# A change to a kernel

A Trainium2 kernel in Tile. Each change is traced through the code before it is run; then its result is given, and at the end why.

## The inputs

From the reference program:

~~~python
D_MODEL = 1024
BATCH = 1
SEQ = 1024
DEPTH = 2
N_MIXERS = 2
N_A_LAYERS = (DEPTH + 1) // 2
N_B_LAYERS = DEPTH // 2
CHUNK = 128
GATE_WIDTH = D_MODEL
GATE_GROUPS = 8
GATE_GROUP_DIM = GATE_WIDTH // GATE_GROUPS
WINDOW_DILATIONS = ((128, 1), (512, 4), (2048, 16))
N_DIL_GROUPS = len(WINDOW_DILATIONS)
ATT_HEADS = 8
HEAD_DIM = 64
ATT_WIDTH = ATT_HEADS * HEAD_DIM
N_BUCKETS = 32
MAX_EXACT = N_BUCKETS // 2
REL_MAX_DISTANCE = max(w for w, _ in WINDOW_DILATIONS)
D_FF = 4 * D_MODEL
EPS = 1e-6
NEG_INF = -1e30
kernel_name = "interleaved_gmlp_dilated_attention_trunk"
_drawn_inputs = setup_inputs
def setup_inputs(seed: int = 0) -> dict:
    key = jax.random.key(seed)
    ks = jax.random.split(key, 16)
    f32 = jnp.float32
    nrm = lambda k, shape, s: jax.random.normal(k, shape, f32) * s
    qkv_cols = 3 * N_DIL_GROUPS * ATT_HEADS * HEAD_DIM
    return {
        "x": jax.random.normal(ks[0], (BATCH, SEQ, D_MODEL), f32),
        "mix_norm_g": 1.0 + nrm(ks[1], (DEPTH, D_MODEL), 0.05),
        "mlp_norm_g": 1.0 + nrm(ks[2], (DEPTH, D_MODEL), 0.05),
        "final_norm_g": 1.0 + nrm(ks[3], (D_MODEL,), 0.05),
        "a_w_in": nrm(ks[4], (N_A_LAYERS, D_MODEL, 2 * GATE_WIDTH), D_MODEL ** -0.5),
        "a_ln_g": 1.0 + nrm(ks[5], (N_A_LAYERS, GATE_WIDTH), 0.05),
        "a_ln_b": nrm(ks[6], (N_A_LAYERS, GATE_WIDTH), 0.02),
        "a_w_s": nrm(ks[7], (N_A_LAYERS, GATE_GROUPS, CHUNK, CHUNK), CHUNK ** -0.5),
        "a_b_s": 1.0 + nrm(ks[8], (N_A_LAYERS, GATE_GROUPS, CHUNK), 0.1),
        "a_w_out": nrm(ks[9], (N_A_LAYERS, GATE_WIDTH, D_MODEL), GATE_WIDTH ** -0.5),
        "b_w_qkv": nrm(ks[10], (N_B_LAYERS, D_MODEL, qkv_cols), D_MODEL ** -0.5),
        "b_w_out": nrm(ks[11], (N_B_LAYERS, ATT_WIDTH, D_MODEL), ATT_WIDTH ** -0.5),
        "rel_bias": nrm(ks[12], (N_BUCKETS, N_DIL_GROUPS * ATT_HEADS), 0.5),
        "w_up": nrm(ks[13], (DEPTH, D_MODEL, D_FF), D_MODEL ** -0.5),
        "w_down": nrm(ks[14], (DEPTH, D_FF, D_MODEL), D_FF ** -0.5),
    }
def setup_inputs(seed=0):
    import zlib
    import numpy as np
    out = dict(_drawn_inputs(seed))
    spreads = {}
    factors = {'a_ln_g': 2.7, 'a_ln_b': 6.621}
    for name, (base, spread) in spreads.items():
        noise = np.random.default_rng([zlib.crc32(name.encode()), seed]).standard_normal(out[name].shape)
        drawn = base * np.exp(spread * noise) if base else spread * noise
        out[name] = __import__('jax').numpy.asarray(drawn.astype(out[name].dtype))
    for name, factor in factors.items():
        out[name] = (out[name] * factor).astype(out[name].dtype)
    return out
~~~

## The kernel

This version passes the check below. Parts that the changes do not touch are left out, as marked.

~~~python
from contextlib import ExitStack, nullcontext
from itertools import chain
import numpy as np
import concourse.bass as bass
import concourse.tile as tile
from concourse import mybir
from concourse._compat import with_exitstack
from concourse.masks import make_identity
F32 = mybir.dt.float32
F32R = mybir.dt.float32r
AF = mybir.ActivationFunctionType
ALU = mybir.AluOpType
PSUM = bass.MemoryType.PSUM
DRAM = bass.MemoryType.DRAM
P = 128
D = 1024
S = 1024
HALF = 512
KT = D // P
EPS = 1e-6
NEG = 1e30
BIG = 3.0e38
DIL = (1, 4, 16)
VEC = 384
def half(s):
    return slice(s * HALF, (s + 1) * HALF)
def blk(b, n=1):
    return slice(b * P, (b + n) * P)
class Event:
    def __init__(self):
        self.t = None
class Flow:
    def __init__(self):
        self.t, self.side = 0.0, []
    def add(self, gen, after=0.0):
        self.side.append([gen, (None, self.t + after)])
    def pe(self, ns):
        self.t += ns
    def ready(self, s):
        ev, at = s[1]
        if ev is None:
            return at
        return None if ev.t is None else ev.t + at
    def step(self, s):
        try:
            w = next(s[0])
            s[1] = (w[0], w[1]) if isinstance(w, tuple) else (None, self.t + w)
        except StopIteration:
            self.side.remove(s)
    def pump(self):
        while True:
            for s in self.side:
                at = self.ready(s)
                if at is not None and at <= self.t:
                    self.step(s)
                    break
            else:
                return
    def run(self, ns):
        self.t += ns
        self.pump()
    def until(self, there):
        while not there():
            at = [a for a in (self.ready(s) for s in self.side) if a is not None]
            self.t = max(self.t, min(at))
            self.pump()
    def drain(self):
        while self.side:
            at = [a for a in (self.ready(s) for s in self.side) if a is not None]
            self.t = max(self.t, min(at))
            self.pump()
ORDER = (1, 2, 0)
COL = 0.422
TRANSPOSE = 115.0
PRIO = 60
WARM = 11
MMB = 3
OPEN = 5
WHOLE = 6
FIRST = 6
LATER = (2, 4, 6)
CALM = (1600.0, 1600.0, 1200.0, 1600.0)
PREPARED = ((1, 2, 3, 4, 5, 6), (7,))
APART = 11
BESIDE = (8, 9, 10)
STEPS = (5, 3)
ROOTS = ((0, 7, 0, 1, 0), (1, 7, 0, 1, 2))
GATE, ROWS, RB, SPREAD = 6, 10000, 5, 10000
NARROW = 68
ASIDE = {768: (4,)}
EARLY = 4
PACE = (1700.0, 1800.0, 3000.0)
LAT = dict(sum=2600.0, rms=2600.0, tile=1600.0, gate=8500.0, soft=5500.0, turn=4200.0, fe=1300.0, v=2000.0, qk=4200.0, merge=2600.0, out=700.0, fex=3.0, ve=1600.0, vd=6000.0, ex=18000.0, ones=900.0)
@with_exitstack
def trunk(ctx: ExitStack, tc: tile.TileContext, xT, w_u, w_v, w_o, w_s, b_s, w_qkv, w_vt, w_bo, rel,
# ... lines 96 to 98 left out
    const = ctx.enter_context(tc.tile_pool(name="const", bufs=1))
    slots = ctx.enter_context(tc.tile_pool(name="slots", bufs=37))
    wpool = ctx.enter_context(tc.tile_pool(name="wpool", bufs=8))
    tpool = ctx.enter_context(tc.tile_pool(name="tpool", bufs=13))
    small = ctx.enter_context(tc.tile_pool(name="small", bufs=3))
    psm = ctx.enter_context(tc.tile_pool(name="psm", bufs=MMB, space=PSUM))
    psa = ctx.enter_context(tc.tile_pool(name="psa", bufs=8 - MMB, space=PSUM))
    dram = ctx.enter_context(tc.tile_pool(name="dram", bufs=2, space=DRAM))
    ctx.enter_context(tc.manual_schedule(engines={mybir.EngineType.PE}))
    def temp():
        return tpool.tile([P, HALF], F32, tag="t", name="t")
    def spare():
        return tpool.tile([P, HALF], F32, tag="b", name="b", bufs=2)
    def rtemp():
        return tpool.tile([P, HALF], F32R, tag="t", name="tr")
    def slot(shape=(P, S), dtype=F32, name="s"):
        return slots.tile(list(shape), dtype, tag="s", name=name)
    class Pair:
        def __init__(self, t):
            self.t = t
            self.hi, self.lo = t if isinstance(t, tuple) else (t[:, 0, :], t[:, 1, :])
        def split(self, src, engine=None):
            n = src.shape[1]
            split(self.hi[:, 0:n], self.lo[:, 0:n], src, engine)
            return self
        def both(self):
            return self.hi, self.lo
    def pair(name="y"):
        return Pair(slot((P, 2, HALF), F32R, name))
    def wpair(name="wp"):
        return Pair(wpool.tile([P, 2, HALF], F32R, tag="w", name=name))
    def raw():
        return tpool.tile([P, HALF], F32, tag="r", name="r", bufs=4)
    def load(src, t=None):
        src, n = src if isinstance(src, list) else [src], 0
        t = raw() if t is None else t
        for x in src:
            nc.sync.dma_start(t[:, n:n + x.shape[1]], x)
            n += x.shape[1]
        return t[:, 0:n]
    def mm_bank():
        return psm.tile([P, HALF], F32, tag="mm", name="mm")
    def at_bank():
        return psa.tile([P, HALF], F32, tag="at", name="at")
    def matmul(out, lhsT, rhs, passes=1, **kw):
        nc.tensor.matmul(out, lhsT, rhs, **kw)
        n = 1
        for d in rhs.shape[1:]:
            n *= d
        flow.pe(max(n, 64) * COL * passes)
    def transpose(out, src):
        nc.tensor.transpose(out, src, ident)
        flow.pe(TRANSPOSE)
    vec = const.tile([P, 7, KT], F32, name="vec")
    nc.scalar.dma_start(vec, vecs)
    ident = const.tile([P, P], F32, name="ident")
    make_identity(nc, ident)
    ones = const.tile([P, P], F32, name="ones")
    nc.vector.memset(ones, 1.0)
    scalars = small.tile([P, 2], F32, name="scalars", bufs=1)
    eps, warm = scalars[:, 0:1], scalars[:, 1:2]
    nc.vector.memset(eps, EPS)
    power = small.tile([P, 4], F32, name="power", bufs=1)
# ... lines 162 to 164 left out
    idle = psa.tile([P, HALF], F32, tag="at", name="idle")
    for _ in range(WARM):
        nc.tensor.matmul(idle[:, 0:P], ones, ones, start=True, stop=True)
    def split(hi, lo, src, engine=None):
        return (nc.scalar.activation(hi, src, AF.Copy).ins,
                (engine or nc.vector).tensor_tensor(lo, src, hi.bitcast(F32), op=ALU.subtract).ins)
    def weight(src, own=None):
        lo = wpool.tile([P, D], F32R, tag="w", name="wlo")
        hi = wpool.tile([P, D], F32R, tag="w", name="whi")
        for i in range(2):
            split(hi[:, half(i)], lo[:, half(i)], load(src[:, half(i)], own and own()))
        return hi, lo
    def mm(bank, w, cols, x, ks=None):
        hi, lo = w
        n = len(cols)
        for k in range(n) if ks is None else ks:
            c = cols[k]
            flow.until(lambda: len(x) > k)
            matmul(bank, hi[:, c], x[k][0], start=(k == 0), stop=False)
            matmul(bank, hi[:, c], x[k][1], start=False, stop=False)
            matmul(bank, lo[:, c], x[k][0], start=False, stop=(k == n - 1))
            flow.pump()
    KCOLS = [blk(k) for k in range(KT)]
    roots = []
    def rsqrt(src, scale, out=None, power_of=True):
        n = src.shape[1]
        if power_of:
            v = small.tile([P, n], F32, tag="rv", name="rv")
            nc.vector.tensor_scalar(v, src, scale, EPS, op0=ALU.mult, op1=ALU.add)
            q = small.tile([P, n], F32, tag="rq", name="rq") if out is None else out
            roots.append(nc.gpsimd.tensor_tensor(q, v, power[:, 0:n], op=ALU.pow).ins)
            return q
        sd = small.tile([P, n], F32, tag="sd", name="sd")
        nc.scalar.activation(sd, src, AF.Sqrt, bias=eps, scale=scale)
        v = small.tile([P, n], F32, tag="rv", name="rv")
        nc.vector.tensor_scalar(v, src, scale, EPS, op0=ALU.mult, op1=ALU.add)
        r = small.tile([P, n], F32, tag="rr", name="rr")
        nc.vector.reciprocal(r, sd)
        a = small.tile([P, n], F32, tag="ra", name="ra")
        nc.vector.tensor_tensor(a, r, v, op=ALU.mult)
        nc.vector.scalar_tensor_tensor(a, a, -0.5, r, op0=ALU.mult, op1=ALU.mult)
        q = small.tile([P, n], F32, tag="rq", name="rq") if out is None else out
        nc.vector.scalar_tensor_tensor(q, a, 1.5, r, op0=ALU.add, op1=ALU.mult)
        return q
    class Square:
        def __init__(self, cols, first=(0,)):
            self.cols, self.acc, self.first, self.begun = cols, None, first, False
            self.n = cols.stop - cols.start
# ... lines 213 to 226 left out
        def total(self):
            x = self.parts.pop(0)
            last = not self.parts
            if not self.begun:
                self.ps = at_bank()
            for b in range(self.n // P):
                matmul(self.ps[:, b:b + 1], x[:, blk(b)], ones[:, 0:1], passes=2, start=not self.begun, stop=last,
                       skip_group_check=True)
                self.begun = True
        def sums(self):
            while len(self.parts) > 1:
                self.total()
                yield LAT["ones"] if self.n == HALF else 0
            self.total()
        def rms(self, out=None, power_of=False):
            with tc.high_priority(offset=PRIO):
                return rsqrt(self.ps[:, 0:self.n // P], 1.0 / D, out, power_of)
    def spread(r):
        pb = at_bank()
        for b in range(r.shape[1]):
            transpose(pb[:, blk(b)], r[:, b:b + 1].to_broadcast([P, P]))
        return pb
    def normed(sq, gi, out):
        yield from sq.sums()
        r = sq.rms()
        yield LAT["rms"]
        pb = spread(r)
        for k in range(KT):
            t = temp()
            nc.vector.scalar_tensor_tensor(t, h[k][:, sq.cols], vec[:, gi, k:k + 1], pb, op0=ALU.mult, op1=ALU.mult)
            hi, lo = pair().both()
            split(hi, lo, t)
            yield LAT["tile"]
            out.append((hi, lo))
    def start_norm(sq, gi):
        out = []
        flow.add(normed(sq, gi, out), LAT["sum"])
        return out
    def add_h(o, cols, ps):
        x = h[o][:, cols]
        nc.vector.tensor_tensor(x, x, ps, op=ALU.add)
    def both(w, cols, ys, out):
        for s in range(2):
            b = mm_bank()
            mm(b, w, cols, ys[s])
            out(s, b)
    SEVEN = (1, 5, 7, 6, 2, 3, 4)
    def three(bank, w, c, x, start, stop, own=slice(0, HALF), **kw):
        matmul(bank, w.hi[:, c], x.hi[:, own], start=start, stop=False, **kw)
        matmul(bank, w.hi[:, c], x.lo[:, own], start=False, stop=False, **kw)
        matmul(bank, w.lo[:, c], x.hi[:, own], start=False, stop=stop, **kw)
    def product(bank, w, xs, more=False):
        for k, x in enumerate(xs):
            three(bank, w, blk(k), x, not more and k == 0, k == len(xs) - 1, skip_group_check=True)
            flow.pump()
    class Weights:
        def __init__(self, src, own=None, place=None, order=(5, 6, 2, 7, 3)):
            self.own, self.place, self.order = own or raw, place or wpair, order
            self.w = {}
            self.r = {ij: load(src(*ij), self.own()) for ij in ((1, 0), (1, 1), (0, 0), (0, 1))}
        def __getitem__(self, p):
            return self.w[p]
        def split(self, p, src):
            self.w[p] = self.place().split(src)
# ... lines 291 to 305 left out
    def ahead(w):
        it = w.steps() if w else iter(())
        return lambda: next(it, None)
    def plain(layer, q):
        w = {}
        for j in range(2):
            for i in range(2):
                w[i, j] = wpair().split(load(w_up[layer, q, i, j]))
        return w
    class Terms:
        def __init__(self):
            self.blocks = {(j, s): [] for j in range(2) for s in range(2)}
            self.t = {1: self.blocks[0, 0], 2: self.blocks[1, 0], 3: self.blocks[1, 1], 4: [], 5: [], 6: [], 7: []}
            self.kept = []
            self.there = [Event() for _ in range(4)]
# ... lines 321 to 391 left out
        def rest(self, n=3):
            for k, x in enumerate(self.kept):
                self.t[7].append(pair("t3").split(x[:, 0, :]))
                if k < n:
                    self.t[4].append(pair("t4").split(x[:, 1, :]))
        def last(self):
            t4 = temp()
            nc.gpsimd.tensor_copy(t4, self.kept[3][:, 1, :])
            return lambda: self.t[4].append(pair("t4").split(t4))
    def start_terms(sq, s, gi, terms):
        flow.add((terms.second if s else terms.first)(sq, gi), LAT["sum"])
    wd = {(i, p): dram.tile([P, 2, HALF], F32, name=f"wd{i}_{p}", bufs=1) for i in (*sum(PREPARED, BESIDE), APART) for p in SEVEN}
    def prepare(unit_list, pace):
        tt = nc.vector.tensor_tensor
        def raws(i):
            n = 3 * (i // 3 * 3 + ORDER[i % 3])
            return [load(w_qkv[n + a][:, half(b)], temp()) for a, b in ((0, 0), (1, 0), (1, 1), (0, 1))]
# ... lines 409 to 412 left out
            def put(p, src):
                hi, lo = rtemp(), rtemp()
                split(hi, lo, src)
                for e, t in enumerate((hi, lo)):
                    nc.sync.dma_start(wd[i, p][:, e, :], t.bitcast(F32))
# ... lines 418 to 434 left out
    LATE = {("dl", 0, a): w_dl[0, a] for a in range(4)}
# ... lines 436 to 438 left out
    LATE_DL = {("dl", 1, a): w_dl[1, a] for a in range(4)}
    wl = {key: dram.tile([P, 2, HALF], F32, name="wl" + "_".join(map(str, key)), bufs=1) for key in (*LATE, *LATE_DL)}
    def fetch(src):
        r = rtemp()
        return r, load(src, r.bitcast(F32))
    unsaved = []
    def save():
        for dst, t in unsaved:
            nc.sync.dma_start(dst, t.bitcast(F32))
        unsaved.clear()
    def placed(dst, held):
        lo, r = held
        hi = rtemp()
        split(hi, lo, r)
        unsaved.extend((dst[:, e, :], t) for e, t in enumerate((hi, lo)))
    def prepare_late(src):
        keys = list(src)
        held = fetch(src[keys[0]])
        yield
        for n, key in enumerate(keys):
            last, held = held, fetch(src[keys[n + 1]]) if n + 1 < len(keys) else None
            placed(wl[key], last)
            yield
# ... lines 462 to 492 left out
    def attended(unit_list, pace):
        for i in unit_list:
            for _ in prepare_apart(i):
                yield pace
                save()
        save()
    coming_late = [chain(prepare_late(LATE), prepare_apart(APART)), prepare_late(LATE_DL)]
    beside = chain(*(prepare_apart(i) for i in BESIDE))
    def late(*key, place=None):
        w = (place or wpair)()
        nc.sync.dma_start(w.t.bitcast(F32), wl[key])
        return w
# ... lines 505 to 509 left out
    rs = const.tile([P, 8], F32, name="rs")
    ys = [[], []]
    sq = [Square(half(0)), Square(half(1))]
    def load_x(s, k):
        nc.sync.dma_start(h[k][:, half(s)], xT[k * P:(k + 1) * P, half(s)])
    begun = []
    def scaled(s, k, square=True):
        x, g = h[k][:, half(s)], vec[:, 0, k:k + 1]
        hi, lo = pair().both()
        if (s, k) == (0, 0):
            nc.vector.tensor_scalar(hi, x, g, None, op0=ALU.mult)
        else:
            begun.append(nc.scalar.activation(hi, x, AF.Copy, scale=g).ins)
        nc.vector.scalar_tensor_tensor(lo, x, g, hi.bitcast(F32), op0=ALU.mult, op1=ALU.subtract)
        ys[s].append((hi, lo))
        if square:
            sq[s].add(k)
    def spread_rms(s):
        pb = spread(rs[:, 4 * s:4 * s + 4])
        nc.scalar.activation(rsb[:, half(s)], pb, AF.Copy)
        yield 0
    gate_raw, gate_split = [], []
    def gate_loads():
        for i in range(2):
            w3 = spare().rearrange("p (g t) -> p g t", g=4)
            nc.scalar.dma_start(w3, w_s[:, 4 * i:4 * i + 4, :])
            gate_raw.append(w3)
# ... lines 537 to 555 left out
    def spatial():
        for n in range(8):
            yield v_done[n], 600
            v = vg[n]
            st = small.tile([P, 2, 6], F32, tag="bn", name="bn")
            for i in range(2):
                nc.vector.bn_stats(st[:, i, :], v[:, i * HALF:(i + 1) * HALF])
            mv = small.tile([P, 2], F32, tag="mv", name="mv")
# ... lines 564 to 588 left out
    def v_out(banks, chunks):
        for n in chunks:
            for f in range(2):
                if (n, f) in banks:
                    if n not in vg:
                        vg[n] = slot(name="vg")
                    gelus.append(nc.scalar.activation(vg[n][:, half(f)], banks.pop((n, f)), AF.Gelu,
                                                      scale=rs[:, n:n + 1]).ins)
            v_done[n].t = v_done[n].t or flow.t
    for gi, chunks in enumerate(((0, 1, 2), (3, 4, 5), (6, 7))):
        banks = {}
        for k in range(KT):
# ... lines 601 to 637 left out
            for e, i, n, f in order:
# ... lines 639 to 643 left out
                if (gi, k, i, f, e) in ROOTS:
# ... lines 645 to 647 left out
                    flow.add(spread_rms(gi), SPREAD)
                if k == 7 and e == 2 and f == 1 and (i or gi == 2):
                    v_out(banks, chunks[:i + 1])
    def u_out(m, s, ps):
        t = temp()
        with tc.high_priority(offset=PRIO):
            nc.vector.tensor_tensor(t, ps, rsb[:, half(s)], op=ALU.mult)
        nc.scalar.activation(t, t, AF.Gelu)
        for b in range(4):
            x = vg[4 * s + b][:, blk(m)]
            nc.vector.tensor_tensor(x, x, t[:, blk(b)], op=ALU.mult)
    def u_split(s):
        out = []
        for m in range(8):
            hi, lo = pair().both()
            for b in range(4):
                split(hi[:, blk(b)], lo[:, blk(b)], vg[4 * s + b][:, blk(m)])
            out.append((hi, lo))
        return out
    us = []
    for tiles in ((0, 1, 2), (3,), (4,), (5, 6, 7)):
# ... lines 669 to 671 left out
        for s in range(2):
            for i, m in enumerate(tiles):
                b = mm_bank()
                mm(b, w[i], KCOLS, ys[s])
                flow.until(lambda: gated[4 * s + 3].t is not None)
# ... lines 677 to 681 left out
    for tiles in ((0, 1), (2,), (3,), (4, 5, 6, 7)):
        w = [weight(w_o[m]) for m in tiles]
        for s in range(2):
            for i, m in enumerate(tiles):
                b = mm_bank()
                mm(b, w[i], KCOLS, us[s])
                add_h(m, half(s), b)
# ... lines 689 to 694 left out
    def hidden_tile(k, what):
        if (k, what) not in hidden:
            hidden[k, what] = dram.tile([P, HALF], F32, tag=f"hid{k}_{what}", name=f"hid{k}_{what}", bufs=1)
        return hidden[k, what]
    def kept(k, terms):
        for what, t in terms.items():
            nc.sync.dma_start(hidden_tile(k, what), t)
    def squared(t, src=None):
        nc.scalar.activation(t, t if src is None else src, AF.Relu)
        nc.scalar.activation(t, t, AF.Square)
    def hidden_terms(q, c11, c21, c12, c22, t2, store=True):
        t3 = spare()
        nc.vector.tensor_tensor(t3, c22, c12, op=ALU.subtract)
        nc.vector.tensor_tensor(c12, c12, c11, op=ALU.subtract)
        if store:
            kept(q, {1: c11, 3: c22, 7: t3, 5: c12})
        nc.vector.tensor_tensor(t2, c22, c12, op=ALU.subtract)
        t4 = spare()
        nc.vector.tensor_tensor(t4, c21, t2, op=ALU.subtract)
        if store:
            kept(q, {2: c21, 6: t2, 4: t4})
        return {1: c11, 3: c22, 7: t3, 5: c12, 2: c21, 6: t2, 4: t4}
    def mlp(layer, x, first, last, stored=None):
        def up_weights(q):
            return Weights(lambda i, j: w_up[layer, q, i, j])
        tiles = [(q, i) for q in range(2) for i in range(2)]
        c = {}
        def held_terms(q):
            hidden_terms(q, c[q, 0, 0], c[q, 1, 0], c[q, 0, 1], c[q, 1, 1], c[q, 0, 0])
        for s in range(2):
            banks = [at_bank() if (n < 2) == (s == 1) else mm_bank() for n in range(4)]
            if s == 0:
                banks = [mm_bank() if n < 3 else at_bank() for n in range(4)]
            order = [(j, k) for j in range(2) for k in range(4)] if s == 0 else [(j, k) for k in range(4) for j in range(2)]
            for n, (j, k) in enumerate(order):
# ... lines 730 to 734 left out
            for b, (q, i) in zip(banks, tiles):
                c[q, i, s] = temp()
                with tc.high_priority(offset=PRIO):
                    squared(c[q, i, s], b)
                if s and i and q == 0:
                    held_terms(q)
            if s == 0:
# ... lines 742 to 745 left out
        def opening(q, w, more):
            a = mm_bank()
            product(a, w[1], x.t[1])
            if q > 2:
# ... lines 750 to 752 left out
            if q == 2:
                with tc.issue_after(evacuated):
                    more()
            d = at_bank()
            product(d, w[5], x.t[5])
            if q > 2:
# ... lines 759 to 761 left out
            if q == 2:
                with tc.issue_after(evacuated):
                    t4 = x.last()
                    more()
            b = at_bank()
            product(b, w[6], x.t[6])
            if q > 2:
                more()
            nc.vector.tensor_tensor(u, u, b, op=ALU.add)
            e = at_bank()
            product(e, w[7], x.t[7])
            if q > 2:
# ... lines 774 to 797 left out
        for q in range(2, 16):
# ... lines 799 to 801 left out
            def more():
                forward()
                calls[0] += 1
                if q >= OPEN and calls[0] in LATER:
                    save()
                    next(coming_late[layer], None)
                if q == 15 and calls[0] == 7:
                    save()
            more()
            if q < OPEN:
                c11, c21, c12, c22 = opening(q, w, more)
            else:
                a = at_bank()
                product(a, w[1], x.t[1])
                more()
                sums = mm_bank()
                with tc.high_priority(offset=PRIO):
                    nc.scalar.activation(sums, a, AF.Copy)
                if down:
                    down.take(14, held, SEVEN[:4])
                d = at_bank()
                product(d, w[5], x.t[5])
                more()
                c22 = temp()
                nc.scalar.activation(c22, d, AF.Copy)
                if down:
                    down.take(14, held, SEVEN[4:])
                product(sums, w[6], x.t[6], True)
                more()
# ... lines 831 to 854 left out
            elif q == 14:
                held = hidden_terms(q, c11, c21, c12, c22, temp(), False)
            else:
                kept(q, {(0, 0): c11, (1, 0): c21, (0, 1): c12, (1, 1): c22})
# ... lines 859 to 861 left out
    class Down:
        def __init__(self, layer):
            self.layer = layer
            self.order = [14, *range(14)]
            self.x = {k: {} for k in self.order}
            self.u = {}
            self.todo = [(t % 4, range(max(0, t - 3), min(t, 14) + 1)) for t in range(18)]
            self.todo[13], self.todo[17] = (1, range(10, 13)), (1, range(13, 15))
        def weights(self, t, **kw):
            a, ks = self.todo[t]
            runs = []
            for k in (self.order[i] for i in ks):
                if runs and k == runs[-1][1]:
                    runs[-1][1] += 1
                else:
                    runs.append([k, k + 1])
            return Weights(lambda i, j: [w_dn[self.layer, a, i, j][:, lo * P:hi * P] for lo, hi in runs],
                           **kw)
        def take(self, k, src, which):
            for p in which:
                self.x[k][p] = pair("hx").split(src[p])
        def early(self, which):
            src = {}
            for n, p in enumerate(which):
                if n % 2 == 0:
                    two = slot((P, 2, HALF), F32, "hr")
                src[p] = load(hidden_tile(0, p), two[:, n % 2, :])
            self.take(0, src, which)
        def inputs(self, t, which):
            k = self.order[t] if t < 15 else 0
            if k:
                self.take(k, {p: load(hidden_tile(k, p), temp()) for p in which}, which)
        def run(self, w):
            for t, (a, ks) in enumerate(self.todo):
# ... lines 896 to 901 left out
                def xs(p):
                    return [self.x[self.order[k]][p] for k in ks]
                def add(i, s, src, engine=nc.vector):
                    return engine.tensor_tensor(hs[i, s], hs[i, s], src, op=ALU.add).ins
                def then(evacuated, p):
                    with tc.issue_after(evacuated) if t < 3 else nullcontext():
                        more()
                        self.inputs(t + 1, (p,))
                    if self.layer == 0 and 5 <= t < 17 and p in STEPS:
                        save()
                        next(beside, None)
                if t == 16:
                    self.ends(0)
                a_ = mm_bank()
                product(a_, w[1], xs(1))
                if t < 4:
# ... lines 918 to 921 left out
                else:
                    more()
                    sums = mm_bank()
                    nc.scalar.activation(sums, a_, AF.Copy)
                    self.inputs(t + 1, (1,))
                d = at_bank()
                product(d, w[5], xs(5))
                then(add(1, 1, d), 5)
                e = at_bank()
                product(e, w[7], xs(7))
                then(add(1, 1, e), 7)
                if t == 16:
                    self.ends(1)
                b = at_bank() if t < 4 else sums
                product(b, w[6], xs(6), t >= 4)
                then(nc.vector.tensor_tensor(self.u[a], self.u[a], b, op=ALU.add).ins, 6)
# ... lines 938 to 950 left out
        def ends(self, s):
            if s == 0:
                self.xe = {}
                self.we = [late("dl", self.layer, a, place=lambda: pair("we")) for a in range(4)]
            for j in range(2):
                self.xe[j, s] = pair("xe").split(load(hidden_tile(15, (j, s)), temp()))
        def close(self, last, stored=None):
            for cols, after in last:
                s, n = cols.start // HALF, cols.stop - cols.start
                own = slice(cols.start - s * HALF, cols.stop - s * HALF)
                sq = Square(cols) if n == HALF else Square(cols, (0, 5, 6))
                for o in range(8):
                    b = mm_bank()
                    for j in range(2):
                        three(b[:, 0:n], self.we[o % 4], blk(2 * (o // 4) + j), self.xe[j, s], j == 0, j == 1, own)
# ... lines 966 to 969 left out
                    sq.add(o)
                after(sq, self.emptied)
    tab = small.tile([33, 24], F32, name="tab", bufs=1)
    nc.vector.memset(tab[32:33, :], NEG)
    nc.scalar.dma_start(tab[0:32, :], rel)
    tabs = [small.tile([33, 24], F32R, name=f"tab{e}", bufs=1) for e in range(2)]
    split(*tabs, tab)
    bvec = dram.tile([8, 3, VEC], F32, name="bvec", bufs=1)
    def bias_rows():
        for g in range(3):
# ... lines 980 to 984 left out
            yield 6000
            ps = at_bank()
            for e, t in enumerate(tabs):
                matmul(ps[0:8, 0:VEC], t[:, 8 * g:8 * g + 8], oh[0:33, 0:VEC], start=e == 0, stop=e == 1)
# ... lines 989 to 991 left out
    def value_weights(r, place=None):
        return [late("vt", k) if ("vt", k) in LATE and r == 0 else (place or wpair)().split(load(w_vt[r, k]))
                for k in range(KT)]
    flow.add(bias_rows(), 120000.0)
    firsts = []
    terms_a = Terms()
    hd = [[dram.tile([P, HALF], F32, name=f"hd{m}_{s}", bufs=1) for s in range(2)] for m in range(KT)]
    def begin_attention(sq, emptied):
        s = sq.cols.start // HALF
        if s == 0:
            with tc.issue_after(emptied):
                firsts.extend(value_weights(0))
        flow.add((terms_a.second_plain if s else terms_a.first)(sq, 2), LAT["sum"])
# ... lines 1005 to 1017 left out
                    bass.AP(tensor=bvec.tensor, offset=off + 64, ap=[[1, 64], [3 * VEC, 2], [1, 64]]))
        return rev, w
    def bias_turn(rev, w):
        t = spare().rearrange("p (a b) -> p a b", a=2)
        src = rev[:, 0:2 * w]
        nc.vector.tensor_copy(t[:, :, 0:w], bass.AP(tensor=src.tensor, offset=src.offset + w - 1,
                                                    ap=[list(src.ap[0]), [w, 2], [-1, w]]))
        return t
    def permuted(t, s, g):
        d = DIL[g]
        if g == 0:
            return t[:, half(s)]
        n = HALF // d
        return t.rearrange("p (r q) -> p q r", r=d)[:, s * n:(s + 1) * n, :]
    def own(t, g):
        return t if g == 0 else t.rearrange("p (q r) -> p q r", r=DIL[g])
    units = [(hp, g) for hp in range(4) for g in ORDER]
    NU = len(units)
    class Unit:
        pass
    U = []
    for hp, g in units:
        u = Unit()
        u.hp, u.g = hp, g
        u.qk, u.scored, u.v, u.pv = Event(), Event(), Event(), Event()
        U.append(u)
    merged = {(hp, i): Event() for hp in range(4) for i in range(2)}
    rested = [Event() for hp in range(4)]
    valued = {(hp, i): Event() for hp in range(4) for i in range(2)}
    vd = [dram.tile([S, 4, 4, 64], F32, name=f"vd{r}", bufs=1) for r in range(3)]
    unit_w = [{} for _ in range(NU)]
    lead, vloads = [], {}
    AHEAD = 7
    def unit_weights():
        tt = nc.vector.tensor_tensor
        for i, w in enumerate(unit_w):
            if (i, 1) in wd:
                for p in (1, 5, 6, 2, 7, 3, 4):
                    t = wpool.tile([P, 2, HALF], F32R, tag="w", name="wp")
                    lead[:] = [nc.sync.dma_start(t.bitcast(F32), wd[i, p]).ins]
                    w[p] = Pair(t)
                    yield
                continue
            n = 3 * (U[i].hp * 3 + U[i].g)
            r00, r10, r01, r11 = (load(w_qkv[n + a][:, half(b)]) for a, b in ((0, 0), (1, 0), (0, 1), (1, 1)))
            def put(p, src):
                w[p] = wpair().split(src)
            put(1, r00)
            tt(r10, r10, r11, op=ALU.add)
            tt(r00, r10, r00, op=ALU.subtract)
            yield
            put(6, r00)
            yield
            put(5, r10)
            tt(r10, r11, r00, op=ALU.subtract)
            yield
            put(2, r01)
            tt(r01, r01, r00, op=ALU.subtract)
            yield
            for p, src in ((7, r10), (3, r01), (4, r11)):
                put(p, src)
                yield
    coming = unit_weights()
    def more():
        if next(coming, 1) == 1:
            next(ending, None)
    def value_store(r, b, src):
        v = slot((P, 4, 4, 64), F32R, "vs")
        p4 = src.rearrange("p (u a c) -> p u a c", u=4, a=2)
        hi, lo = v[:, :, 0:4:2, :], v[:, :, 1:4:2, :]
        nc.scalar.activation(hi, p4, AF.Copy)
        nc.vector.tensor_tensor(lo, p4, hi.bitcast(F32), op=ALU.subtract)
        nc.sync.dma_start(vd[r][blk(b)], v.bitcast(F32))
    VSEQ = (1, 2, 5, 6, 7, 3, 4)
    def value_operands():
        tt = nc.vector.tensor_tensor
        parts = {1: ((1, 0),), 2: ((1, 4),), 5: ((2, 0), (2, 4)), 6: ((1, 0),), 7: ((2, 4),), 3: ((1, 4),), 4: ((2, 4),)}
        order = [(p, k) for p in VSEQ for k in range(4)]
        fetched = lambda p, k: [load(w_vt[a, b + k], raw() if p == 5 and not b else temp()) for a, b in parts[p]]
        total, held = {}, [fetched(*x) for x in order[:EARLY]]
        for n, (p, k) in enumerate(order):
            r = held.pop(0)
            if n + EARLY < len(order):
                held.append(fetched(*order[n + EARLY]))
            x = r[0]
            if p == 5:
# ... lines 1104 to 1111 left out
    def all_values():
        operands, wv = value_operands(), []
        for s in range(2):
            ks = range(KT) if s == 0 else [4 * j + k for k in range(4) for j in range(2)]
            banks = [mm_bank() if s == 0 and x < 3 else at_bank() for x in range(4)]
            for n, k in enumerate(ks):
                y = terms_a.blocks[k // 4, s]
                flow.until(lambda: len(y) > k % 4)
                for b, bank in enumerate(banks):
                    x, w, c = y[k % 4], firsts[k], blk(b)
                    matmul(bank, x.hi[:, c], w.hi, start=(k == 0), stop=False)
                    matmul(bank, x.hi[:, c], w.lo, start=False, stop=False)
                    matmul(bank, x.lo[:, c], w.hi, start=False, stop=(k == KT - 1))
                    flow.pump()
                if s:
# ... lines 1127 to 1131 left out
        def added(x, bank):
            t = temp()
            nc.vector.tensor_tensor(t, x, bank, op=ALU.add)
            return t
        sums = None
        for n, p in enumerate(VSEQ):
            if p == 1:
                sums = banks = [at_bank() for _ in range(4)]
            elif p in (2, 5):
                others = banks = [mm_bank() if b < 3 else at_bank() for b in range(4)]
            else:
                banks = others if p == 3 else sums
# ... lines 1144 to 1148 left out
            for b, bank in enumerate(banks):
                u, k1 = uk[b][:, 0, :], uk[b][:, 1, :]
                for k in range(4):
                    flow.until(lambda: len(x) > k)
                    c, last = blk(b), k == 3
                    matmul(bank, x[k].hi[:, c], w[k].hi, start=k == 0 and opens, stop=False, skip_group_check=True)
                    matmul(bank, x[k].hi[:, c], w[k].lo, start=False, stop=False, skip_group_check=True)
                    matmul(bank, x[k].lo[:, c], w[k].hi, start=False, stop=last, skip_group_check=True)
                    flow.pump()
                if p in (1, 6):
# ... lines 1159 to 1169 left out
                if 0 < n < 6:
                    wv.append(next(operands))
                elif n == 6 and b:
                    more()
            if n == 5:
# ... lines 1175 to 1196 left out
    def place(g, kb):
        return (kb % 2, kb // 2) if g == 1 else (kb // 4, kb % 4)
    def unit_qk(i):
# ... lines 1200 to 1208 left out
        def place_of(m, s):
            if m not in qk:
                qk[m] = [slot((P, S), F32R, f"{'qk'[m]}{e}") for e in range(2)]
            return [permuted(t, s, g) for t in qk[m]]
        def halves(m, s, src):
            hi, lo = place_of(m, s)
            sc = -0.125 if m == 0 else 1.0
            with tc.high_priority(offset=PRIO):
                nc.scalar.activation(hi, src, AF.Copy, scale=sc)
                nc.vector.scalar_tensor_tensor(lo, src, sc, hi.bitcast(F32), op0=ALU.mult, op1=ALU.subtract)
        def total(x0, x1, t=None):
            t = temp() if t is None else t
            with tc.high_priority(offset=PRIO):
                nc.vector.tensor_tensor(t, x0, x1, op=ALU.add)
            return t
        def copied(out, src):
            with tc.high_priority(offset=PRIO):
                nc.scalar.activation(out, src, AF.Copy)
            return out
        a = mm_bank()
        product(a, w[1], x[1])
        more()
        sums = copied(mm_bank(), a)
        d = mm_bank()
        product(d, w[5], x[5])
        more()
        k1 = copied(temp(), d)
        product(sums, w[6], x[6], True)
        more()
        q1 = copied(temp(), sums)
        product(a, w[2], x[2], True)
        more()
        halves(0, 0, own(a, g))
        product(sums, w[7], x[7], True)
        more()
        if i > 0:
            flow.until(lambda: U[i - 1].scored.t is not None)
        if i < NU - 1:
            U[i + 1].bias = bias_turn(*U[i + 1].rev)
        halves(1, 1, own(total(k1, sums, k1), g))
        product(d, w[3], x[3], True)
        more()
        halves(0, 1, own(total(q1, d, q1), g))
        product(sums, w[4], x[4], True)
        more()
        halves(1, 0, own(sums, g))
        u.q, u.k = qk[0], qk[1]
        u.qk.t = flow.t
    def geometry(g, j):
        if g == 2:
            keys = [(2 * j, 1), (2 * j + 1, 1)]
        elif g == 1:
            keys = [(2 * j, 1), (2 * j, 2)]
        else:
            keys = [(2 * j - 1, 2) if j else (0, 1), (2 * j, 2)]
        at = [0, keys[0][1] * P]
        return keys, at, at[1] + keys[1][1] * P
    def scores(u, j):
        keys, at, width = geometry(u.g, j)
        sb = [at_bank(), at_bank()]
        for i in range(2):
            kc = blk(*keys[i])
            c = slice(at[i], at[i] + keys[i][1] * P)
            for a, b in ((0, 0), (0, 1), (1, 0)):
                for hd in range(2):
                    r = slice(64 * hd, 64 * hd + 64)
                    matmul(sb[hd][:, c], u.q[a][r, blk(2 * j + i)], u.k[b][r, kc],
                           start=(a == 0 and b == 0), stop=(a == 1))
        ps = []
        for hd in range(2):
# ... lines 1279 to 1289 left out
        return ps
    def turned(u, j, ps, last=False):
        _, _, width = geometry(u.g, j)
        out = []
        for p in ps:
            pt = at_bank()
            for b in range(width // P):
                transpose(pt[:, blk(b)], p[:, blk(b)])
            ph, pl = pair("p").both() if last else (rtemp(), rtemp())
            with tc.high_priority(offset=PRIO):
                split(ph[:, :width], pl[:, :width], pt[:, :width])
            out.append((ph, pl))
        return out
    def values(u, j, pts):
        keys, at, _ = geometry(u.g, j)
        parts = {}
        for i in range(2):
            for x in range(keys[i][1]):
                parts.setdefault(keys[i][0] + x, []).append((at[i] + x * P, i * P))
        pv = at_bank()
        wide = [kb for kb in parts if len(parts[kb]) > 1]
        rest = [kb for kb in parts if len(parts[kb]) == 1]
# ... lines 1312 to 1315 left out
        for hd in range(2):
            for n, (kb, e) in enumerate(seq_):
# ... lines 1318 to 1320 left out
                va = u.V[tv][:, at_, 2 * hd:2 * hd + 2, :].rearrange("p a c -> p (a c)")
                matmul(pv[0:m, oc:oc + w], va[:, 0:m], pts[hd][e][:, pc:pc + w], start=(hd == 0 and n == 0),
                       stop=n == len(seq_) - 1, skip_group_check=True)
        for hd in range(2):
# ... lines 1325 to 1332 left out
    calm = [0.0]
    def turn_for(after):
        while flow.t < calm[0]:
            yield calm[0] - flow.t
        calm[0] = flow.t + after
    def scorer():
        for n, (i, j) in enumerate(seq):
            u = U[i]
            if j == 0:
                yield u.qk, LAT["qk"]
                u.st = small.tile([P, 8, 2, 2], F32, tag=f"st{u.g}", name=f"st{u.g}", bufs=2)
# ... lines 1344 to 1347 left out
            scored_at[n].t = flow.t
            if u.g == 0 and j % 2:
                flow.add(merge(u.hp, j // 2), LAT["soft"])
            if j == 3:
# ... lines 1352 to 1355 left out
    def turner():
        for n, (i, j) in enumerate(seq):
            yield scored_at[n], LAT["soft"]
            if 0 < n and i < NU - 1:
                yield valued_at[n - 1], 300
            yield from turn_for(CALM[1])
            turned_p[n] = turned(U[i], j, probs.pop(n), i == NU - 1)
            turned_at[n].t = flow.t
            yield 300
    def valuer():
        for n, (i, j) in enumerate(seq):
# ... lines 1367 to 1376 left out
            if j == 3:
                u.pv.t = flow.t
            if u.g == 0 and j % 2:
                valued[u.hp, j // 2].t = flow.t
            yield 0
    ex = {}
    exchanged = {(hp, g): Event() for hp in range(4) for g in (1, 2)}
    def exchange(u):
        g = u.g
        sc = dram.tile([S, 4], F32, tag=f"sc{g}", name=f"sc{g}")
# ... lines 1387 to 1394 left out
        e = small.tile([P, 8, 2, 2], F32, tag=f"ex{g}", name=f"ex{g}", bufs=1)
# ... lines 1396 to 1400 left out
    def merge(hp, i):
        for g in (1, 2):
            yield exchanged[hp, g], 3000
        us_ = {u.g: u for u in U if u.hp == hp}
        b4 = slice(4 * i, 4 * i + 4)
        e = [(us_[0].st if g == 0 else ex[hp, g])[:, b4] for g in range(3)]
        quick = tc.high_priority(offset=PRIO)
        quick.__enter__()
        mn = small.tile([P, 4, 2], F32, tag="mn", name="mn", bufs=2)
        nc.vector.tensor_tensor(mn, e[0][:, :, :, 0], e[1][:, :, :, 0], op=ALU.min)
        nc.vector.tensor_tensor(mn, mn, e[2][:, :, :, 0], op=ALU.min)
        f = small.tile([P, 3, 4, 2], F32, tag="f", name="f", bufs=2)
        for g in range(3):
            nc.vector.tensor_tensor(f[:, g], mn, e[g][:, :, :, 0], op=ALU.subtract)
        nc.scalar.activation(f, f, AF.Exp)
        dn = small.tile([P, 4, 2], F32, tag="dn", name="dn", bufs=2)
        d2 = small.tile([P, 4, 2], F32, tag="d2", name="d2", bufs=2)
        nc.vector.tensor_tensor(dn, f[:, 0], e[0][:, :, :, 1], op=ALU.mult)
        for g in (1, 2):
            nc.vector.tensor_tensor(d2, f[:, g], e[g][:, :, :, 1], op=ALU.mult)
            nc.vector.tensor_tensor(dn, dn, d2, op=ALU.add)
        nc.vector.reciprocal(dn, dn)
        for g in range(3):
            nc.vector.tensor_tensor(f[:, g], f[:, g], dn, op=ALU.mult)
        quick.__exit__(None, None, None)
        yield LAT["merge"]
        def factors(g):
            fe = temp()
            with tc.high_priority(offset=PRIO):
                nc.scalar.activation(fe.rearrange("p (b a c) -> p b a c", b=4, a=2),
                                     f[:, g, :, :, None].to_broadcast([P, 4, 2, 64]), AF.Copy)
            return fe
        def spread_factors(fe):
            pb = at_bank()
            for b in range(4):
                transpose(pb[:, blk(b)], fe[:, blk(b)])
            return pb
        rest = None
        fe_ns = LAT["fe"] * (2.2 if hp == 3 else LAT["fex"])
        for g in (1, 2):
            fe = factors(g)
            if g == 2 and hp == 3:
                mine = factors(0)
            yield fe_ns
            if hp < 3:
                yield from turn_for(CALM[3])
            pb = spread_factors(fe)
            t = temp()
            with tc.issue_after(whole[hp, 0]) if hp == 3 and (hp, 0) in whole else nullcontext():
                nc.vector.tensor_tensor(own(t, g), permuted(us_[g].N, i, g), own(pb, g), op=ALU.mult)
            if rest is None:
                rest = t
            else:
                nc.vector.tensor_tensor(rest, rest, t, op=ALU.add)
        if i == 1:
            rested[hp].t = flow.t
        fe = mine if hp == 3 else factors(0)
        yield 0 if hp == 3 else fe_ns
        yield valued[hp, i], 1500 if hp < 3 else 0
        if hp < 3:
            yield from turn_for(CALM[3])
        N = us_[0].N[:, half(i)]
        pb = spread_factors(fe)
        with tc.high_priority(offset=PRIO):
            nc.vector.tensor_tensor(N, N, pb, op=ALU.mult)
            whole[hp, i] = nc.vector.tensor_tensor(N, N, rest, op=ALU.add).ins
        yield LAT["sum"]
# ... lines 1468 to 1470 left out
    def split_N(hp, i):
        N = [u for u in U if u.hp == hp and u.g == 0][0].N[:, half(i)]
        if hp < 3:
            od = dram.tile([P, 2, HALF], F32, name=f"od{hp}_{i}", bufs=1)
            o = rtemp(), rtemp()
            split(*o, N)
            for e, t in enumerate(o):
                nc.sync.dma_start(od[:, e, :], t.bitcast(F32))
            kept_outs[hp, i] = od
        else:
            with tc.high_priority(offset=PRIO):
                outs[hp, i] = Pair(slot((P, 2, HALF), F32R, "o")).split(N)
    def outs_load(hp, i):
        t = slot((P, 2, HALF), F32R, "o")
        nc.sync.dma_start(t.bitcast(F32), kept_outs[hp, i])
        outs[hp, i] = Pair(t)
    wbo = {}
    def proj_load(hp, b):
        wbo[hp, b] = late("bo", hp, b)
    def h_load(s, ms):
        for m in ms:
            if s == 0:
                h[m] = slot(name="h")
            nc.sync.dma_start(h[m][:, half(s)], hd[m][s])
# ... lines 1495 to 1497 left out
        def behind(load, *args):
            with tc.issue_after(vloads[NU - 2]):
                load(*args)
        yield
        flow.until(lambda: NU - 2 in vloads)
        for hp in range(2):
            behind(outs_load, hp, 0)
        behind(h_load, 0, range(4))
        behind(proj_load, 0, 0)
        behind(proj_load, 1, 0)
        yield
        behind(proj_load, 2, 0)
        behind(h_load, 0, range(4, 8))
        yield
        behind(proj_load, 0, 1)
        flow.until(lambda: (2, 0) in kept_outs)
        behind(outs_load, 2, 0)
        yield
        behind(proj_load, 1, 1)
        yield
        behind(proj_load, 2, 1)
        yield
        for hp in range(2):
            behind(outs_load, hp, 1)
        behind(h_load, 1, range(8))
        yield
    ending = end_loads()
    def project(i, hps, after=None, ms=range(KT)):
        held, ms = {}, list(ms)
        def begin(m):
            held[m] = mm_bank()
            if not after:
                nc.scalar.activation(held[m], h[m][:, half(i)], AF.Copy)
        def leave(m, b):
            nc.scalar.activation(h[m][:, half(i)], b, AF.Copy)
        left = None
        begin(ms[0])
        for n, m in enumerate(ms):
            b = held.pop(m)
            for hp in hps:
                three(b, wbo[hp, m // 4], blk(m % 4), outs[hp, i], bool(after) and hp == hps[0], hp == hps[-1],
                      skip_group_check=True)
                if hp == hps[0]:
                    if left:
                        leave(*left)
                        left = None
                    if n + 1 < len(ms):
                        begin(ms[n + 1])
                flow.pump()
            if after:
                add_h(m, half(i), b)
                after(m)
            else:
                left = m, b
            yield
        if left:
            leave(*left)
    all_values()
    for gen in (scorer, turner, valuer):
        flow.add(gen())
    for i in range(NU):
# ... lines 1559 to 1568 left out
    rest = project(1, range(3), ms=range(WHOLE))
    while (3, 0) not in outs and next(rest, 1) is None:
        pass
    flow.until(lambda: (3, 0) in outs)
# ... lines 1573 to 1595 left out
    def final(sq):
        yield from sq.sums()
        r = sq.rms(None, True)
        yield LAT["rms"]
        pb = spread(r)
        n = HALF // sq.n
        out = outT.rearrange("(k p) t -> p k t", p=P)
        aside = ASIDE.get(sq.cols.start, ())
        if aside:
            copied = temp()[:, 0:sq.n]
            nc.scalar.activation(copied, pb[:, 0:sq.n], AF.Copy)
        for k in range(0, KT, n):
            t = temp().rearrange("p (k t) -> p k t", k=n)
            for i in range(n):
# ... lines 1610 to 1613 left out
                else:
                    nc.vector.scalar_tensor_tensor(t[:, i, :], x, g, pb[:, 0:sq.n], op0=ALU.mult, op1=ALU.mult)
            nc.sync.dma_start(out[:, k:k + n, sq.cols], t)
            yield LAT["out"]
    def finish(sq, emptied):
        flow.add(final(sq), LAT["sum"])
    mlp(1, terms, first, [(half(0), finish), (quarter(2), finish), (quarter(3), finish)])
    flow.drain()
def _bucket(d):
    n_buckets, exact, far = 32, 16, 2048
    nf = np.maximum(d, 1).astype(np.float32)
    large = exact + (np.log(nf / np.float32(exact)) / np.float32(np.log(far / exact))
                     * np.float32(n_buckets - exact)).astype(np.int32)
    return np.where(d < exact, d, np.minimum(large, n_buckets - 1))
def _onehot():
    e = np.zeros((33, 3, VEC), np.float32)
    rel = np.arange(VEC) - (P - 1)
    for g, d in enumerate(DIL):
        ok = (rel >= 0) & (rel <= P)
        row = np.where(ok, _bucket(np.clip(rel, 0, P) * d), 32)
        e[row, g, np.arange(VEC)] = np.where(ok, -1.0, 1.0)
    return e
def _stationary(w):
    k, m = w.shape
    return np.ascontiguousarray(w.reshape(k // P, P, m // P, P).transpose(2, 1, 0, 3).reshape(m // P, P, k))
def kernel(**inputs):
# ... lines 1640 to 1666 left out
    }
    nc = bacc.Bacc("TRN2", target_bir_lowering=False, num_devices=1, dynamic_dma_scratch_size=128)
    maps, args = {}, []
    for name, v in arrays.items():
        v = np.ascontiguousarray(v)
        maps[f"in_{name}"] = v
        args.append(nc.dram_tensor(f"in_{name}", v.shape, mybir.dt.from_np(v.dtype), kind="ExternalInput").ap())
    args.append(nc.dram_tensor("outT", (D, S), F32, kind="ExternalOutput").ap())
# ... lines 1675 to 1679 left out
~~~

## The check

Each version is built for the chip and then run in the instruction-level simulator with its race detector on. The run must end, and the outputs must be finite and agree with the reference within bounds. A version can fail by a data race, a semaphore race, a deadlock, NaN or inf, wrong values, a read of memory that it has not written, or a refusal by the build. The simulator fills memory that was never written with NaN and refuses most reads of bytes that still belong to an earlier tile. Tile gives a tile its slot at its first write; tiles of one tag take their slots in the order in which the code first writes them, while other ready work may be reordered; a deadlock over slots is found when the kernel is built.

## Change 1, to the kernel above

~~~diff
--- before.py
+++ after.py
@@ -1045,6 +1045,7 @@
     rested = [Event() for hp in range(4)]
     valued = {(hp, i): Event() for hp in range(4) for i in range(2)}
     vd = [dram.tile([S, 4, 4, 64], F32, name=f"vd{r}", bufs=1) for r in range(3)]
+    unused = [False]
     unit_w = [{} for _ in range(NU)]
     lead, vloads = [], {}
     AHEAD = 7
@@ -1242,7 +1243,9 @@
         product(sums, w[7], x[7], True)
         more()
         if i > 0:
+            unused[0] = True
             flow.until(lambda: U[i - 1].scored.t is not None)
+            unused[0] = False
         if i < NU - 1:
             U[i + 1].bias = bias_turn(*U[i + 1].rev)
         halves(1, 1, own(total(k1, sums, k1), g))
@@ -1431,7 +1434,8 @@
                                      f[:, g, :, :, None].to_broadcast([P, 4, 2, 64]), AF.Copy)
             return fe
         def spread_factors(fe):
-            pb = at_bank()
+            pb = mm_bank() if unused[0] else at_bank()
+            unused[0] = False
             for b in range(4):
                 transpose(pb[:, blk(b)], fe[:, blk(b)])
             return pb
~~~

### Trace

1. The diff, in order.
- Hunk 1: adds a Python flag, `unused = [False]`. It touches no memory.
- Hunk 2: sets the flag true around `flow.until(lambda: U[i - 1].scored.t is not None)` in `unit_qk`, for i = 1..11, and clears it afterwards.
- Hunk 3: `spread_factors` takes `mm_bank()` (pool `psm`, tag `mm`, 3 banks) when the flag is set, else `at_bank()` (5 banks), then clears the flag. The shape stays [P, 512] F32, one full bank.

2. Flag life. The flag is true only while `flow.until` pumps. If `scored.t` is already set, nothing is pumped and the version emits the same instructions as before. Otherwise one spread at most takes an `mm` bank per wait, since the first resets the flag. The list is made in the enclosing function, so both closures reach it. `transpose` adds the same `flow.pe(TRANSPOSE)`, so the emission order does not move.

3. Which banks are live at the wait? A unit takes `a`, then `sums = copied(mm_bank(), a)`, then `d`. Before the wait, `halves(0, 0, own(a, g))` reads `a` for the last time. After it, `product(d, w[3], x[3], True)` and `product(sums, w[4], x[4], True)` use only `d` and `sums`. With `a`=0, `sums`=1, `d`=2, the spread gets bank 0 once both `halves` readers are done. Three banks suffice, and a fourth live tile is never asked for.

4. Is the spread bank released? Its reader, `nc.vector.tensor_tensor(own(t, g), ..., own(pb, g))` or the `N` multiply, follows with no `yield`. Neither needs a later `mm` tile. Four transposes cover columns 0..511, all of what is read, so no unwritten bytes are read. VectorE reading PSUM with its other input in SBUF is legal.

5. Could the transpose wait in a circle? It needs `halves(0, 0)` done, which first writes two `slots` tiles for q. Suspected occupancy out of 37: terms 7 x 4 = 28, old q and k 4, N up to 3, V perhaps 2. At i = 3, 6 or 9 that can reach 37, and q would then wait for the old scores, which come after the transpose in PE's manual order. This would be a cycle. `v_load` and `values` are partly left out, so the V pool and the moment N is first written cannot be settled. The question stays open as a deadlock risk, present only if a spread falls inside the wait.

6. Written bits. `sums` is seeded by a ScalarE copy and then accumulated with `start=False`. The Trainium skill's PSUM page says such a matmul adds only where `has_written` is set, and that a first matmul clears the whole bank's bits. If each of the four transposes opens its own group, only the last 128 columns of the spread bank keep their bits. Would that bank become a `sums` bank next?

7. Slots by hand under rotation: unit i uses 0, 1, 2 and the spread 0. Unit i+1 then has `a`=1, `sums`=2, `d`=0. `product(d, w[5], x[5])` starts a group and writes all 512 columns, restoring the bits. If the earliest-released bank is chosen instead, `a` of unit i+1 takes 0, and its full-width product restores them. Only a choice that puts `sums` on bank 0 loses the seed, and the page does not fix that choice.

8. Last trip, i = 11. Afterwards `project` seeds `mm` banks by ScalarE with no starting product, so a spread there would leave a damaged seed bank. `merge(2, 1)` is added when U[8] is scored, during unit 9, so its spreads are expected around units 9 and 10. The printed latencies make unit 11 unlikely.

9. Does the wait pump a spread at all? Scores start 4200 ns after qk. The four calm values, 1600 + 1600 + 1200 + 1600, space the later ones. Six products of 12 matmuls at 216 ns take about 15.6 µs, plus side work. A merge begun at j = 1 needs 5500 + 2600 + 3900 ns before its first spread, which lies near or after j = 3. A spread inside the wait is possible but rare; `scorer` is partly left out.

10. Weighing. The riskiest access is the transposes into `a`'s old bank. Ordering is closed by the `halves(0, 0)` release, and the bits by the next full-width `start` product. Remaining risks are wrong values through a lost seed, then a slot cycle through q. A pass is forecast, with modest confidence.

Verdict before the run: it passes the check (chance of passing: 51 in 100).

### Result

The version deadlocked.

~~~text
DeadlockException: Deadlock detected!
Tile b_11706 (needed by I-11707, InstTensorCopy from kernel.py::1023) is waiting for a slot of tag 'b' (without tag= or offset=, a tile's tag is its name) of pool 'tpool' (bufs=2); all of that tag's slots are held by b_10907, b_11273.
Tile tr_11628 (needed by I-11630, InstActivation from kernel.py::169) is waiting for a slot of tag 't' of pool 'tpool' (bufs=13); all of that tag's slots are held by t_11369, t_11483, t_11488, t_11519, t_11561, t_11580, t_11585, t_11611, t_11613, tr_11544, tr_11545, tr_11552, tr_11553.
Tile q1_11618 (needed by I-11620, InstTensorScalarPtr from kernel.py::1219) is waiting for a slot of tag 's' of pool 'slots' (bufs=37); all of that tag's slots are held by N_10851, N_11194, V_11513, V_11514, k0_11276, k1_11277, q0_11154, q0_11617, q1_11155, t4_9729, t4_9741, t4_9760, t4_9779, t5_9503, t5_9516, t5_9530, t5_9544, t6_9559, t6_9591, t6_9642, t6_9681, t7_9572, t7_9616, t7_9655, t7_9710, y_9068, y_9094, y_9114, y_9140, y_9169, y_9182, y_9205, y_9215, y_9222, y_9245, y_9271, y_9297.
Tile mm_11642 (needed by I-11643, InstMatmult from kernel.py::150) is waiting for a slot of tag 'mm' (without tag= or offset=, a tile's tag is its name) of pool 'psm' (bufs=3); all of that tag's slots are held by mm_11371, mm_11433, mm_11435.
Tile wp_11787 (needed by I-11788, InstDMACopy from kernel.py::1058) is waiting for a slot of tag 'w' of pool 'wpool' (bufs=8); all of that tag's slots are held by wp_11311, wp_11365, wp_11431, wp_11517, wp_11559, wp_11615, wp_11640, wp_11768.
If the tiles on a line above must be live at the same time, raise bufs= for their tag or give some of them another tag.
  line 1679, in kernel: with tile.TileContext(nc) as tc:
~~~

## Why change 1 failed

Another version passed the same check. Against the failing version:

~~~diff
--- before.py
+++ after.py
@@ -1434,7 +1434,7 @@
                                      f[:, g, :, :, None].to_broadcast([P, 4, 2, 64]), AF.Copy)
             return fe
         def spread_factors(fe):
-            pb = mm_bank() if unused[0] else at_bank()
+            pb = at_bank()
             unused[0] = False
             for b in range(4):
                 transpose(pb[:, blk(b)], fe[:, blk(b)])
@@ -1529,7 +1529,7 @@
     def project(i, hps, after=None, ms=range(KT)):
         held, ms = {}, list(ms)
         def begin(m):
-            held[m] = mm_bank()
+            held[m] = at_bank() if after and i and m % 2 else mm_bank()
             if not after:
                 nc.scalar.activation(held[m], h[m][:, half(i)], AF.Copy)
         def leave(m, b):
~~~

`pb = mm_bank() if unused[0] else at_bank()` makes a spread need a fourth `mm` bank while `unit_qk` holds three. `mm_11371`, `mm_11433` and `mm_11435` are likely `a`, `sums` and `d`. `mm_11642` is needed by I-11643, likely the spread's first transpose.

`a` is released only after both operations in `halves(0, 0, own(a, g))`. The `lo` write, I-11620, needs `q1_11618`, but all 37 slots of tag `s` are taken: 28 `y`/`t4` to `t7` tiles, 2 `N`, 2 `V`, the 4 old q/k tiles, and `q0_11617`. The old q/k tiles are freed by the previous unit's remaining scores. Those are emitted later in the same `flow.until(lambda: U[i - 1].scored.t is not None)`, so in PE's manual order they stand behind the transpose.

The cycle is transpose, `a`, `q1`, old q/k, scores, transpose. The waits on tags `b`, `t` and `w` likely follow from it. The deciding rule is from the code and message: PE order is manual, and a slot returns only after its tile's last access.

The repair's `pb = at_bank()` makes the spread independent of `a`, as in the original kernel, so scores can run and free slots. This is a cure. The `begin` hunk concerns a later phase and does not bear on it.

On a chip. The build stops while the instructions are being ordered, so no program exists and nothing reaches a chip.

The trace in hindsight. Step 5 drew the right cycle and then left it open over unseen `V` and `N` details. Yet `halves` writes two new `s` tiles before `a` is free, and the old q/k tiles wait for scores emitted in the very loop that sets the flag. With 28 + 4 + 2 + 2 = 36 slots taken, only one is left for two q tiles. Step 3 had declared "Three banks suffice" from the readers of `a` alone, without asking what those readers wait for.

Step 9 called a spread inside the wait "possible but rare" on rough latencies. The message shows an `mm` tile wanted while three are held. Its arithmetic was also off: products 1, 5, 6, 2 and 7 precede the wait, so five products of 12 matmuls, about 13.0 µs, not six. Step 10 then ranked the cycle below a lost seed that steps 6 and 7 had not shown. Its statement that ordering "is closed by the `halves(0, 0)` release" did not ask what that release waits for: it is one of the links of the cycle, because it waits for a slot, and the old q/k tiles free theirs only after later scores.

To carry over. When a tile on a manually ordered engine moves to a pool whose bank is freed only by a pending evacuation, trace what that evacuation's own outputs wait for; if their slots are freed by later instructions on the same engine, the move closes a cycle.
